# Finer-grained start of the value projection: quartered first token blocks, per-slice weight preparation, four PSUM banks in rotation, and a reordered norm schedule

A Trainium2 kernel in raw Bass, reviewed for correctness before it was run.

## The reference

~~~python
import math
import jax, jax.numpy as jnp
from jax import lax
import numpy as np
D_MODEL = 1024
BATCH = 1
SEQ = 2048
DEPTH = 1
N_MIXERS = 4
BLOCK = 128
EPS = 1e-6
SB_HEADS = 16
SB_HEAD_DIM = D_MODEL // SB_HEADS
SB_WIDTH = SB_HEADS * SB_HEAD_DIM
GM_WIDTH = 2 * D_MODEL
GM_CHUNK = 128
GM_GROUPS = 16
CV_WIDTH = 2 * D_MODEL
CV_KERNEL = 31
FX_HEADS = 16
FX_HEAD_DIM = D_MODEL // FX_HEADS
FX_WIDTH = FX_HEADS * FX_HEAD_DIM
kernel_name = "hybrid_sb_gmlp_conv_fox_trunk"
def _layer_counts():
    return [len(range(kind, DEPTH, N_MIXERS)) for kind in range(N_MIXERS)]
def rmsnorm(x, g):
    xf = x.astype(jnp.float32)
    y = xf * lax.rsqrt(jnp.mean(xf * xf, axis=-1, keepdims=True) + EPS)
    return (y * g.astype(jnp.float32)).astype(x.dtype)
def layernorm(x, g, b):
    xf = x.astype(jnp.float32)
    mu = jnp.mean(xf, axis=-1, keepdims=True)
    xc = xf - mu
    var = jnp.mean(xc * xc, axis=-1, keepdims=True)
    y = xc * lax.rsqrt(var + EPS) * g.astype(jnp.float32) + b.astype(jnp.float32)
    return y.astype(x.dtype)
def stick_breaking_attention(q, k, v):
    B, S, H, Dh = q.shape
    scale = 1.0 / math.sqrt(Dh)
    outs = []
    for t0 in range(0, S, BLOCK):
        kend = t0 + BLOCK
        z = jnp.einsum('bthd,bshd->bhts', q[:, t0:kend], k[:, :kend]).astype(jnp.float32) * scale
        t_idx = t0 + jnp.arange(BLOCK)[:, None]
        s_idx = jnp.arange(kend)[None, :]
        mask = s_idx < t_idx
        log_beta = jax.nn.log_sigmoid(z)
        log_rem = jnp.where(mask, jax.nn.log_sigmoid(-z), 0.0)
        after = lax.cumsum(log_rem, axis=3, reverse=True) - log_rem
        w = jnp.where(mask, jnp.exp(log_beta + after), 0.0)
        outs.append(jnp.einsum('bhts,bshd->bthd', w.astype(v.dtype), v[:, :kend]))
    return jnp.concatenate(outs, axis=1)
def forgetting_attention(q, k, v, log_f):
    B, S, H, Dh = q.shape
    scale = 1.0 / math.sqrt(Dh)
    cum = jnp.cumsum(log_f, axis=1).transpose(0, 2, 1)
    outs = []
    for t0 in range(0, S, BLOCK):
        kend = t0 + BLOCK
        logits = jnp.einsum('bthd,bshd->bhts', q[:, t0:kend], k[:, :kend]).astype(jnp.float32) * scale
        logits = logits + cum[:, :, t0:kend, None] - cum[:, :, None, :kend]
        t_idx = t0 + jnp.arange(BLOCK)[:, None]
        s_idx = jnp.arange(kend)[None, :]
        p = jax.nn.softmax(jnp.where(s_idx <= t_idx, logits, -jnp.inf), axis=-1)
        outs.append(jnp.einsum('bhts,bshd->bthd', p.astype(v.dtype), v[:, :kend]))
    return jnp.concatenate(outs, axis=1)
def mixer_stick_breaking(h, w_in, w_out):
    B, S, _ = h.shape
    proj = jnp.einsum('bsd,de->bse', h, w_in)
    q, k, v, g = jnp.split(proj, 4, axis=-1)
    hs = (B, S, SB_HEADS, SB_HEAD_DIM)
    o = stick_breaking_attention(q.reshape(hs), k.reshape(hs), v.reshape(hs)).reshape(B, S, SB_WIDTH)
    return jnp.einsum('bse,ed->bsd', o * jax.nn.silu(g), w_out)
def mixer_chunked_gmlp(h, w_in, v_ln_g, v_ln_b, w_s, b_s, w_out):
    B, S, _ = h.shape
    proj = jnp.einsum('bsd,de->bse', h, w_in)
    uv, g = proj[..., :2 * GM_WIDTH], proj[..., 2 * GM_WIDTH:]
    uv = jax.nn.gelu(uv)
    u, v = jnp.split(uv, 2, axis=-1)
    v = layernorm(v, v_ln_g, v_ln_b)
    tril = jnp.tril(jnp.ones((GM_CHUNK, GM_CHUNK), w_s.dtype))
    vc = v.reshape(B, S // GM_CHUNK, GM_CHUNK, GM_GROUPS, GM_WIDTH // GM_GROUPS)
    s = jnp.einsum('gts,bnsgc->bntgc', w_s * tril, vc) + b_s.T[None, None, :, :, None]
    o = u * s.reshape(B, S, GM_WIDTH)
    return jnp.einsum('bse,ed->bsd', o * jax.nn.silu(g), w_out)
def mixer_conformer_conv(h, w_in, conv_w, conv_b, ln_g, ln_b, w_out):
    proj = jnp.einsum('bsd,de->bse', h, w_in)
    a, b, g = jnp.split(proj, 3, axis=-1)
    y = a * jax.nn.sigmoid(b)
    y = lax.conv_general_dilated(
        y, conv_w[:, None, :], window_strides=(1,), padding=[(CV_KERNEL - 1, 0)],
        dimension_numbers=('NWC', 'WIO', 'NWC'), feature_group_count=CV_WIDTH) + conv_b
    y = jax.nn.silu(layernorm(y, ln_g, ln_b))
    return jnp.einsum('bse,ed->bsd', y * jax.nn.silu(g), w_out)
def mixer_forgetting(h, w_in, b_f, w_out):
    B, S, _ = h.shape
    proj = jnp.einsum('bsd,de->bse', h, w_in)
    q = proj[..., :FX_WIDTH]
    k = proj[..., FX_WIDTH:2 * FX_WIDTH]
    v = proj[..., 2 * FX_WIDTH:3 * FX_WIDTH]
    g = proj[..., 3 * FX_WIDTH:4 * FX_WIDTH]
    f_logit = proj[..., 4 * FX_WIDTH:].astype(jnp.float32) + b_f.astype(jnp.float32)
    log_f = jax.nn.log_sigmoid(f_logit)
    hs = (B, S, FX_HEADS, FX_HEAD_DIM)
    o = forgetting_attention(q.reshape(hs), k.reshape(hs), v.reshape(hs), log_f).reshape(B, S, FX_WIDTH)
    return jnp.einsum('bse,ed->bsd', o * jax.nn.silu(g), w_out)
def setup_inputs(seed: int = 0) -> dict:
    key = jax.random.key(seed)
    ks = iter(jax.random.split(key, 32))
    nA, nB, nC, nD = _layer_counts()
    f32 = jnp.float32
    def nrm(shape, scale):
        return jax.random.normal(next(ks), shape, f32) * scale
    def gain(n, width):
        return 1.0 + nrm((n, width), 0.02)
    d_in = D_MODEL ** -0.5
    return {
        "x": nrm((BATCH, SEQ, D_MODEL), 1.0),
        "a_norm": gain(nA, D_MODEL),
        "a_w_in": nrm((nA, D_MODEL, 4 * SB_WIDTH), d_in),
        "a_w_out": nrm((nA, SB_WIDTH, D_MODEL), SB_WIDTH ** -0.5),
        "b_norm": gain(nB, D_MODEL),
        "b_w_in": nrm((nB, D_MODEL, 3 * GM_WIDTH), d_in),
        "b_v_ln_g": gain(nB, GM_WIDTH),
        "b_v_ln_b": nrm((nB, GM_WIDTH), 0.02),
        "b_w_s": nrm((nB, GM_GROUPS, GM_CHUNK, GM_CHUNK), GM_CHUNK ** -0.5),
        "b_b_s": 1.0 + nrm((nB, GM_GROUPS, GM_CHUNK), 0.1),
        "b_w_out": nrm((nB, GM_WIDTH, D_MODEL), GM_WIDTH ** -0.5),
        "c_norm": gain(nC, D_MODEL),
        "c_w_in": nrm((nC, D_MODEL, 3 * CV_WIDTH), d_in),
        "c_conv_w": nrm((nC, CV_KERNEL, CV_WIDTH), CV_KERNEL ** -0.5),
        "c_conv_b": nrm((nC, CV_WIDTH), 0.02),
        "c_ln_g": gain(nC, CV_WIDTH),
        "c_ln_b": nrm((nC, CV_WIDTH), 0.02),
        "c_w_out": nrm((nC, CV_WIDTH, D_MODEL), CV_WIDTH ** -0.5),
        "d_norm": gain(nD, D_MODEL),
        "d_w_in": nrm((nD, D_MODEL, 4 * FX_WIDTH + FX_HEADS), d_in),
        "d_b_f": 3.0 + nrm((nD, FX_HEADS), 0.5),
        "d_w_out": nrm((nD, FX_WIDTH, D_MODEL), FX_WIDTH ** -0.5),
        "final_norm": 1.0 + nrm((D_MODEL,), 0.02),
    }
def reference(x, a_norm, a_w_in, a_w_out, b_norm, b_w_in, b_v_ln_g, b_v_ln_b, b_w_s, b_b_s, b_w_out,
              c_norm, c_w_in, c_conv_w, c_conv_b, c_ln_g, c_ln_b, c_w_out,
              d_norm, d_w_in, d_b_f, d_w_out, final_norm):
    for i in range(DEPTH):
        kind, j = i % N_MIXERS, i // N_MIXERS
        if kind == 0:
            x = x + mixer_stick_breaking(rmsnorm(x, a_norm[j]), a_w_in[j], a_w_out[j])
        elif kind == 1:
            x = x + mixer_chunked_gmlp(rmsnorm(x, b_norm[j]), b_w_in[j], b_v_ln_g[j], b_v_ln_b[j],
                                       b_w_s[j], b_b_s[j], b_w_out[j])
        elif kind == 2:
            x = x + mixer_conformer_conv(rmsnorm(x, c_norm[j]), c_w_in[j], c_conv_w[j], c_conv_b[j],
                                         c_ln_g[j], c_ln_b[j], c_w_out[j])
        else:
            x = x + mixer_forgetting(rmsnorm(x, d_norm[j]), d_w_in[j], d_b_f[j], d_w_out[j])
    return rmsnorm(x, final_norm)
_drawn_inputs = setup_inputs
def setup_inputs(seed=0):
    import zlib
    import numpy as np
    out = dict(_drawn_inputs(seed))
    spreads = {}
    factors = {'a_norm': 4.658, 'final_norm': 2.825}
    for name, (base, spread) in spreads.items():
        noise = np.random.default_rng([zlib.crc32(name.encode()), seed]).standard_normal(out[name].shape)
        drawn = base * np.exp(spread * noise) if base else spread * noise
        out[name] = __import__('jax').numpy.asarray(drawn.astype(out[name].dtype))
    for name, factor in factors.items():
        out[name] = (out[name] * factor).astype(out[name].dtype)
    return out
~~~

## The kernel before

This version passed the check below.

Parts that the change does not touch are left out, as marked.

~~~python
import concourse.bass as bass
from concourse import mybir
from contextlib import ExitStack
F32 = mybir.dt.float32
F32R = mybir.dt.float32r
BF16 = mybir.dt.bfloat16
ALU = mybir.AluOpType
ACT = mybir.ActivationFunctionType
P = 128
S = 2048
D = 1024
H = 16
DH = D // H
KT = D // P
NB = S // P
CH = 512
NC = S // CH
CB = CH // P
EPS = 1e-6
Z_SCALE = DH ** -0.5
HD = D // 2
HH = H // 2
GB = 2
GT = GB * P
SCRATCH = 1024
KB = 1024
AT_IDENT = SCRATCH + 128
AT_HT_HI = AT_IDENT + 512
AT_HT_LO = AT_HT_HI + 64 * KB
BASE = AT_HT_LO + 64 * KB
AT_W = [(BASE + 8 * KB * b, BASE + 8 * KB * b + 4 * KB) for b in range(2)]
AT_Y = BASE + 16 * KB
AT_X = BASE + 24 * KB
AT_U = BASE + 32 * KB
AT_RT = BASE + 56 * KB
AT_DV = BASE + 68 * KB
AT_OST = BASE + 80 * KB
AT_A = BASE + 84 * KB
AT_B = BASE + 86 * KB
AT_MASK = BASE + 88 * KB
AT_VT = BASE + 90 * KB
AT_SMALL = AT_VT + 512
AT_WV = [(BASE, BASE + 16 * KB), (BASE + 32 * KB, BASE + 48 * KB)]
AT_XT = [BASE + 64 * KB, BASE + 68 * KB, BASE + 72 * KB]
AT_XROW = [BASE + 76 * KB, BASE + 84 * KB]
AT_VST = AT_OST
AT_JUNK = BASE + 92 * KB
AT_VFIRST = AT_U + 16 * KB
AT_PAIR = BASE + 76 * KB
AT_WSTAGE = [(BASE + a * KB, BASE + b * KB) for a, b in ((16, 24), (20, 28), (84, 76))]
RW = len(AT_WSTAGE)
AT_WO_HI = AT_HT_HI
AT_WO_LO = AT_HT_LO
AT_SLOT = [(AT_HT_HI + 32 * KB, AT_HT_HI + 40 * KB, AT_HT_LO + 32 * KB),
           (AT_HT_HI + 48 * KB, AT_HT_HI + 56 * KB, AT_HT_LO + 48 * KB)]
AT_SLOT += [(BASE + at * KB, BASE + (at + 8) * KB, BASE + (at + 16) * KB) for at in (0, 24, 48)]
AT_XAGAIN = [AT_HT_LO + 40 * KB, AT_HT_LO + 44 * KB, BASE + 72 * KB, BASE + 76 * KB]
AT_NORM_ROW = AT_HT_LO + 56 * KB
# ... lines 59 to 64 left out
QPM = 3 * KT
LAST_G = KT - 2
# ... lines 67 to 84 left out
TILES = column_tiles()
GROUPS = projection_groups()
NT = len(TILES)
NG = len(GROUPS)
GROUP_OF = {(TILES[t][0], TILES[t][1], c): g for g, (t, c) in enumerate(GROUPS)}
FIRST_G = [min(g for g, (t, _) in enumerate(GROUPS) if t == n) for n in range(NT)]
FINAL_G = [max(g for g, (t, _) in enumerate(GROUPS) if t == n) for n in range(NT)]
def stores_through(g):
    return sum(16 if TILES[t][0] == "g" else 32 for t, _ in GROUPS[:g + 1])
GATES_STORED = stores_through(NG - 1)
# ... lines 95 to 97 left out
STEPS = [(h, c, j, r) for h in range(H) for c in range(NC) for j in range(c, NC) for r in range(CB)]
HS = len(STEPS) // H
NS = len(STEPS)
LEAD_SCORES = 9
LEAD_TURN = 2
LEAD_SCAN = 6
RU, RZ, RT, RO, RP = 3, 2, 3, 2, 2
TURN_AFTER = 4
BEFORE = 4
LEAD_FILL = 6
FILL_NUM, FILL_DEN = 677, 200
# ... lines 109 to 116 left out
DONE = [done_step(g) for g in range(NG)]
LOAD_W = {DONE[FINAL_G[t - 2]] + 1: t for t in range(2, NT)}
HI_W = {n + 5: t for n, t in LOAD_W.items()}
LO_W = {n + 7: t for n, t in LOAD_W.items()}
GROUPS_DONE = {n: [g for g in range(BEFORE, NG) if DONE[g] == n] for n in range(-LEAD_SCORES, NS + 8)}
WO_FROM = DONE[GROUP_OF["g", KT - 1, 1]] + 1
WO_AT = {WO_FROM + k: k for k in range(KT)}
def each_head(offsets):
    return {max(HS * h + at, -LEAD_SCORES): (h, j) for h in range(H) for j, at in enumerate(offsets) if h or j > 1}
PAIR_LOAD = each_head((-17, -14, -10, -3))
PAIR_DIF = each_head((-14, -11, -7, 0))
PAIR_HI = each_head((-12, -9, -5, 2))
PAIR_LO = each_head((-10, -7, -3, 4))
TG = S // GT
OUTM = GB * 2 * QPM
RG = len(AT_SLOT)
RX = len(AT_XAGAIN)
SHORT_FROM = DONE[GROUP_OF["g", KT - 1, 2]] + 1
LAST_K_FROM = NS - HS + 4 * CB + 3
REST_FROM = DONE[NG - 1] + 1
PIECE = 2
PIECES = KT // PIECE
PIECE_STEP = [SHORT_FROM + 4, SHORT_FROM + 8, SHORT_FROM + 12, LAST_K_FROM + 4] + [REST_FROM + at for at in (6, 7, 8, 10)]
LAST_PIECE_STEP = PIECE_STEP[-1] + 4
SUM_AT = {n: i for i, n in enumerate(PIECE_STEP)}
GATE_AT = {n + 2: i for i, n in enumerate(PIECE_STEP)}
LOW_AT = {n + 4: i for i, n in enumerate(PIECE_STEP)}
OUT_FROM = REST_FROM
OUT_FILL = 6
# ... lines 146 to 161 left out
CHAIN = 5
def rms_chain(nc, dve, chain, count, mean_sq, root, recip, tmp):
    def link(ins):
        nonlocal count
        ins.then_inc(chain, 1)
        count = count + 1
        dve.wait_ge(chain, count)
    link(nc.vector.reciprocal(recip, root))
    link(nc.vector.tensor_tensor(tmp, recip, recip, ALU.mult))
# ... lines 171 to 174 left out
def all_stages(nc, x, xT, a_norm, w_v, w_qkg, w_out, wo_low_parts, v_dram, qk_hi, qk_lo, g_dram, o_hi, o_lo,
                         final_norm, out):
    with ExitStack() as ctx:
        def sem(name):
            return ctx.enter_context(nc.semaphore(name))
        def sems(name, count):
            return [sem(f"{name}{n}") for n in range(count)]
        ident = place(nc, "ident", [P, P], F32, AT_IDENT)
# ... lines 183 to 191 left out
        vb = [place(nc, f"v_next{n}", [P, CB, DH], F32, AT_PAIR + 2 * KB * n + KB) for n in range(2)]
        junk = place(nc, "square_junk", [P, D], BF16, AT_JUNK)
        norm_col = place(nc, "a_norm_col", [P, KT], F32, AT_SMALL)
        stat = place(nc, "stat", [P, NB, 4], F32, AT_SMALL + 32)
        scale = place(nc, "token_scale", [P, NB], F32, AT_SMALL + 32 + 256)
        zeros = place(nc, "zeros", [H, DH], F32, AT_SMALL + 352)
        v_first = place(nc, "v_first_rows", [NB, D], F32, AT_VFIRST)
        w_hi = [place(nc, f"w_hi{b}", [P, KT, P], F32R, AT_W[b][0]) for b in range(2)]
        w_lo = [place(nc, f"w_lo{b}", [P, KT, P], F32R, AT_W[b][1]) for b in range(2)]
        w_raw = [place(nc, f"w_raw{b}", [P, KT, P], F32, AT_W[b][1]) for b in range(2)]
        made_hi = place(nc, "made_hi", [P, CH], F32R, AT_A)
        made_lo = place(nc, "made_lo", [P, CH], F32R, AT_B)
        k_parts = place(nc, "k_parts", [P, S], F32R, AT_Y)
# ... lines 205 to 229 left out
        def pb(name):
            return ctx.enter_context(nc.psum_tensor(name, [P, CH], F32))
        z_ps = [pb(f"z_ps{n}") for n in range(RZ)]
        t_ps = [pb(f"turn_ps{n}") for n in range(RT)]
        o_ps = pb("o_ps")
        p_ps = [pb(f"proj_ps{n}") for n in range(RP)]
        row_ps = z_ps + t_ps[:2]
        y_ps = [p_ps, z_ps, t_ps[:2], [t_ps[2], o_ps]]
        s_ident = sem("ident_ready")
        s_norm = sem("norm_col_loaded")
        s_x = sems("x_loaded", 2)
        s_xT = sems("xT_loaded", 3)
        s_wnormed = sem("w_raw_times_norm")
        s_wvraw = [sems(f"wv{f}_raw_loaded", 4) for f in range(2)]
        s_wvhi = sem("wv_hi_ready")
        s_wvlo = sem("wv_lo_ready")
        s_sumsq = sem("sum_squares_ready")
        s_mean = sem("mean_square_ready")
        s_root = sem("root_ready")
        s_chain = sem("rms_chain")
        s_row = sem("scale_turned")
        s_scaled = sem("xT_scaled")
        s_hhi = sem("hT_hi_ready")
        s_hlo = sem("hT_lo_ready")
        s_v = sem("v_ready")
        s_vst = sem("v_evacuated")
        s_vout = sems("v_stored", 2)
        s_zero = sem("zero_row_ready")
        s_zrow = sem("zero_row_stored")
# ... lines 259 to 315 left out
        s_laststored = sem("last_columns_stored")
        def block_of(s):
            return s // CB, slice((s % CB) * P, (s % CB + 1) * P)
        def piece_ks(i):
            k = i % PIECES * PIECE
            return slice(k, k + PIECE)
        def y_banks(n):
            return y_ps[max(n - 1, 0) % len(y_ps)]
        def quarter(q):
            return slice(2 * q, 2 * q + 2)
        def v_stored(eng, v):
            eng.wait_ge(s_vout[v % 2], sum(32 if n % NB else 16 for n in range(v % 2, v + 1, 2)))
        def dv_free(eng, h, j):
            if h and j < NC - 1:
                eng.wait_ge(s_dvused, (NC - 1) * (h - 1) + j + 1)
            if h and j == NC - 1:
                eng.wait_ge(s_o, NC * h)
        with nc.Block() as block:
            @block.sync
            def _(sp):
                def load_x(s):
                    if s >= 2:
                        sp.wait_ge(s_sumsq, s - 1)
                    sp.dma_start(xrow[s % 2][:], x[s * P:(s + 1) * P, :]).then_inc(s_x[s % 2], 16)
                def load_xT(n):
                    if n >= 3:
                        sp.wait_ge(s_hlo, n - 2)
                    sp.dma_start(xt[n % 3][:], xT[n % NB]).then_inc(s_xT[n % 3], 16)
                def load_wv(f, q):
                    sp.dma_start(wv_raw[f][:, quarter(q), :], w_v[f, :, quarter(q), :]).then_inc(s_wvraw[f][q], 16)
                def load_pair(h, j):
                    d = NC * h + j
                    if d >= 2:
                        sp.wait_ge(s_dlo, d - 1)
                    blocks = slice(j * CB, (j + 1) * CB)
                    sp.dma_start(va[d % 2][:], v_dram[h, 0:P, blocks, :]).then_inc(s_va[d % 2], 16)
# ... lines 352 to 362 left out
                def store_out_weight(k):
                    rows = slice(k * P, (k + 1) * P)
                    sp.wait_ge(s_wolo, k + 1)
                    sp.dma_start(wo_low_parts[rows, :], as_f32(stage_lo[k % RW][:])).then_inc(s_wost[k % RW], 16)
                def out_weights_stored(k):
                    for n in range(RW):
                        sp.wait_ge(s_wost[n], 16 * len(range(n, k + 1, RW)))
                def load_k(h, j):
                    sp.wait_ge(s_gst, stores_through(GROUP_OF["k", h // 2, j]))
                    if h:
                        sp.wait_ge(s_z, STEPS.index((h - 1, j, j, CB - 1)) + 1)
                    rows, cols = slice(D + h * DH, D + (h + 1) * DH), slice(j * CH, (j + 1) * CH)
                    sp.dma_start(as_f32(k_parts[0:DH, cols]), qk_hi[rows, cols]).then_inc(s_k[j], 16)
                    sp.dma_start(as_f32(k_parts[DH:P, cols]), qk_lo[rows, cols]).then_inc(s_k[j], 16)
                def load_q(h, c):
                    sp.wait_ge(s_gst, stores_through(GROUP_OF["q", h // 2, c]))
# ... lines 379 to 382 left out
                    for tile, top, bottom in ((q_parts, qk_hi, qk_lo), (q_swapped, qk_lo, qk_hi)):
                        sp.dma_start(as_f32(tile[c % 2][0:DH, :]), top[rows, cols]).then_inc(s_q[c % 2], 16)
                        sp.dma_start(as_f32(tile[c % 2][DH:P, :]), bottom[rows, cols]).then_inc(s_q[c % 2], 16)
                def chunk_stored(c):
                    sp.wait_ge(s_oout[c % RO], 32 * ((NC * (H - 1) + c) // RO + 1))
                def load_group(t, k, loaded):
                    rows, cols = slice(k.start * P, k.stop * P), slice(t * GT, (t + 1) * GT)
                    for tile, src in ((oa, o_hi), (ob, o_lo), (gt, g_dram)):
                        sp.dma_start(tile[t % RG][:, k, :], src[rows, cols].rearrange("(k p) t -> p k t", p=P)).then_inc(loaded, 16)
                def load_xy(b):
                    if b >= RX:
                        sp.wait_ge(s_stored[b % RX], 16 * (b // RX))
                    sp.dma_start(xy[b % RX][:], x[b * P:(b + 1) * P, :]).then_inc(s_xy[b % RX], 16)
                load_wv(0, 0)
                sp.dma_start(norm_col[:], a_norm).then_inc(s_norm, 16)
                load_xT(0)
                sp.wait_ge(s_wvraw[0][0], 16)
                load_xT(1)
                load_wv(0, 1)
                load_wv(0, 2)
                load_x(0)
                load_wv(0, 3)
                load_xT(2)
                load_x(1)
                for s in range(3, NB):
                    load_xT(s)
                    load_x(s - 1)
                    if s in (7, 9, 11, 13):
                        load_wv(1, (s - 7) // 2)
                load_x(NB - 1)
                sp.wait_ge(s_zero, 1)
                sp.dma_start(v_dram[:, P, NB - 1, :], zeros[:]).then_inc(s_zrow, 16)
                load_xT(NB)
                load_xT(NB + 1)
                for s in range(NB):
                    if s == 1:
                        sp.wait_ge(s_v, NB)
# ... lines 420 to 515 left out
            def _(pool):
# ... lines 517 to 525 left out
                for t in range(NT):
                    pool.wait_ge(s_wraw[t % 2], 16 * (t // 2 + 1))
                    for k in range(KT):
                        last = nc.gpsimd.tensor_scalar(w_raw[t % 2][:, k, :], w_raw[t % 2][:, k, :], norm_col[:, k:k + 1], None, ALU.mult)
                    last.then_inc(s_wnormed, 1)
                for t in range(2, TG):
                    pool.wait_ge(s_in[t % RG], 48 * (t // RG + 1))
# ... lines 533 to 538 left out
            def _(pe):
                def turn_scale(s):
                    c, tok = block_of(s)
                    pe.wait_ge(s_chain, CHAIN * (s + 1))
                    nc.tensor.transpose(row_ps[c][:, tok], scale[:, s:s + 1].to_broadcast([P, P]), ident[:]).then_inc(s_row, 1)
                def products(v, ks):
                    f, (c, tok) = v // NB, block_of(v % NB)
                    for k in ks:
                        for n, (a, b) in enumerate(((hT_hi, wv_hi[f]), (hT_hi, wv_lo[f]), (hT_lo, wv_hi[f]))):
                            last = nc.tensor.matmul(p_ps[v % 2][:], a[:, c, k, tok], b[:, k, :],
                                                    start=(k == 0 and n == 0), stop=(k == KT - 1 and n == 2))
                    return last
                for q in range(KT // 2):
                    pe.wait_ge(s_wvlo, q + 1)
                    for v in range(2):
                        if q == 0:
                            pe.wait_ge(s_hlo, v + 1)
                        last = products(v, range(2 * q, 2 * q + 2))
                        if q == KT // 2 - 1:
                            last.then_inc(s_v, 1)
                pe.wait_ge(s_ident, 2)
                for v in range(2, 2 * NB):
                    if v < NB:
                        pe.wait_ge(s_hlo, v + 1)
                    if v == NB:
                        pe.wait_ge(s_wvlo, KT)
                    pe.wait_ge(s_vst, v - 1)
                    products(v, range(KT // 2))
                    if TURN_AFTER <= v < NB + TURN_AFTER:
                        turn_scale(v - TURN_AFTER)
                    products(v, range(KT // 2, KT)).then_inc(s_v, 1)
                def project(start, stop):
                    for i in range(start, stop):
                        g, n = i // QPM, i % QPM
                        t, c = GROUPS[g]
                        if n == 0:
                            if g == FIRST_G[t]:
                                pe.wait_ge(s_wlo, t + 1)
                            if t < 2:
                                pe.wait_ge(s_hlo, NB + (c + 1) * CB)
                            if g < RP:
                                pe.wait_ge(s_vst, 2 * NB - RP + g + 1)
                            else:
                                pe.wait_ge(s_plo, g - RP + 1)
# ... lines 583 to 585 left out
                        if n == QPM - 1:
                            last.then_inc(s_p, 1)
                def scores(m):
                    h, c, j, r = STEPS[m]
# ... lines 590 to 599 left out
                    nc.tensor.matmul(out, q_parts[c % 2][:, tau], k_parts[:, sig], start=True, stop=False)
                    nc.tensor.matmul(out, q_swapped[c % 2][:, tau], k_parts[:, sig], start=False, stop=True).then_inc(s_z, 1)
                def turn(m):
                    _, c, j, _ = STEPS[m]
# ... lines 604 to 606 left out
                    for t in range(turn_width(m) // P):
                        lo = t * P if j == c else 0
                        last = nc.tensor.transpose(t_ps[m % RT][:, t * P:(t + 1) * P],
                                                   u_t[unit][t][:, r * P - lo:(r + 1) * P - lo], ident[:])
                    last.then_inc(s_t, 1)
                def weigh(m):
                    h, c, j, r = STEPS[m]
# ... lines 614 to 625 left out
                    elif j == c and r == CB - 1:
                        last.then_inc(s_dvused, 1)
                def put_out(start, stop):
                    for i in range(start, stop):
# ... lines 630 to 645 left out
                        if m == 0 and n >= len(y_ps) + 1:
                            pe.wait_ge(s_res, 2 * (n - len(y_ps)) + f + 1)
                        a, b = ((m_hi, wo_hi), (m_hi, wo_lo), (m_lo, wo_hi))[m % 3]
                        tok = slice(n % GB * P, (n % GB + 1) * P)
                        last = nc.tensor.matmul(y_banks(n)[f][:], a[t % RG][:, k, tok], b[:, k, f * CH:(f + 1) * CH],
                                                start=(m == 0), stop=(m == QPM - 1))
                        if m == QPM - 1:
                            last.then_inc(s_y, 1)
                project(0, filled(-LEAD_SCORES - 1))
                pe.wait_ge(s_vfirst, 16)
                for k in range(KT):
                    last = nc.tensor.transpose(t_ps[2][:, k * NB:(k + 1) * NB], v_first[:, k * P:(k + 1) * P], ident[0:NB, 0:NB])
                last.then_inc(s_vturned, 1)
                for n in range(-LEAD_SCORES, NS):
                    if inside(n + LEAD_SCORES):
# ... lines 661 to 673 left out
            def _(act):
                def square(s):
                    act.wait_ge(s_x[s % 2], 16 * (s // 2 + 1))
                    if s:
                        act.wait_ge(s_sumsq, s)
                    nc.scalar.activation(junk[:], xrow[s % 2][:], ACT.Square, accum_out=stat[:, s, 0:1]).then_inc(s_sumsq, 1)
                def root(s):
                    act.wait_ge(s_mean, s + 1)
                    nc.scalar.activation(stat[:, s, 2:3], stat[:, s, 1:2], ACT.Sqrt).then_inc(s_root, 1)
                def h_hi(n):
                    c, tok = block_of(n % NB)
                    if n < NB:
                        act.wait_ge(s_xT[n % 3], 16 * (n // 3 + 1))
                    else:
                        act.wait_ge(s_scaled, n - NB + 1)
                        act.wait_ge(s_v, n + 1)
                    nc.scalar.activation(hT_hi[:, c, :, tok], xt[n % 3][:], ACT.Copy).then_inc(s_hhi, 1)
                def wv_high(f, q):
                    act.wait_ge(s_wvraw[f][q], 16)
                    for k in range(2 * q, 2 * q + 2):
                        last = nc.scalar.activation(wv_hi[f][:, k, :], wv_raw[f][:, k, :], ACT.Copy, scale=norm_col[:, k:k + 1])
                    last.then_inc(s_wvhi, 1)
                def empty_v(v):
                    f, t = v // NB, v % NB
                    act.wait_ge(s_v, v + 1)
                    if v >= 2:
                        v_stored(act, v - 2)
                    act.wait_ge(s_chain, CHAIN * (t + 1))
                    nc.scalar.activation(vst[v % 2][:], p_ps[v % 2][:], ACT.Copy, scale=scale[:, t:t + 1]).then_inc(s_vst, 1)
                    act.wait_ge(s_vst, v + 1)
                    heads = slice(f * HH, (f + 1) * HH)
                    rows = vst[v % 2][:].rearrange("p (h n) -> p h n", h=HH)
                    act.dma_start(v_dram[heads, 0:P, t, :].rearrange("h p n -> p h n"), rows).then_inc(s_vout[v % 2], 16)
                    if t:
                        act.dma_start(v_dram[heads, P:P + 1, t - 1, :].rearrange("h p n -> p h n"), rows[0:1]).then_inc(s_vout[v % 2], 16)
                def dv_hi(h, j):
                    d = NC * h + j
                    act.wait_ge(s_dif, d + 1)
                    dv_free(act, h, j)
                    nc.scalar.activation(dv_head[:, j * CB:(j + 1) * CB, 0:DH], va[d % 2][:], ACT.Copy).then_inc(s_dhi, 1)
                def weight_hi(t):
                    act.wait_ge(s_wnormed, t + 1)
                    nc.scalar.activation(w_hi[t % 2][:], w_raw[t % 2][:], ACT.Copy).then_inc(s_whi, 1)
                def made_high(g):
                    kind = TILES[GROUPS[g][0]][0]
# ... lines 719 to 721 left out
                    if kind == "g":
                        nc.scalar.activation(as_f32(made_hi[:]), p_ps[g % RP][:], ACT.Sigmoid).then_inc(s_phi, 1)
                    else:
                        nc.scalar.activation(made_hi[:], p_ps[g % RP][:], ACT.Copy).then_inc(s_phi, 1)
                def store_made(g):
                    t, c = GROUPS[g]
# ... lines 728 to 731 left out
                    if kind == "g":
                        act.dma_start(g_dram[row:row + P, cols], as_f32(made_lo[:])).then_inc(s_gst, 16)
                    else:
                        act.dma_start(qk_hi[row:row + P, cols], as_f32(made_hi[:])).then_inc(s_gst, 16)
                        act.dma_start(qk_lo[row:row + P, cols], as_f32(made_lo[:])).then_inc(s_gst, 16)
                def out_weight_hi(k):
                    act.wait_ge(s_woraw[k % RW], 16 * (k // RW + 1))
                    nc.scalar.activation(stage_hi[k % RW][:], stage_raw[k % RW][:], ACT.Copy).then_inc(s_wohi, 1)
                def out_weight_high(k):
                    act.wait_ge(s_woagain[k], 16)
                    nc.scalar.activation(wo_hi[:, k, :], wo_raw[:, k, :], ACT.Copy).then_inc(s_woparts, 1)
                def stick(m):
                    w = CH - score_cols(m)
                    act.wait_ge(s_z, m + 1)
                    nc.scalar.activation(u_t[(m // CB) % RU][STEPS[m][3]][:, 0:w], z_ps[m % RZ][:, 0:w],
                                         ACT.Sigmoid, scale=-Z_SCALE).then_inc(s_u, 1)
                def hi(m):
                    w = turn_width(m)
                    act.wait_ge(s_t, m + 1)
                    nc.scalar.activation(rt_hi[m % RT][:, 0:w], t_ps[m % RT][:, 0:w], ACT.Copy).then_inc(s_hi, 1)
                def empty(e):
                    act.wait_ge(s_o, e + 1)
                    if e >= RO:
                        act.wait_ge(s_oout[e % RO], 32 * (e // RO))
                    nc.scalar.activation(o_st[e % RO][:], o_ps[:], ACT.Copy).then_inc(s_ost, 1)
                def store_o(e):
                    h, c = e // NC, e % NC
                    rows, cols = slice(h * DH, (h + 1) * DH), slice(c * CH, (c + 1) * CH)
                    act.wait_ge(s_ost, e + 1)
                    act.dma_start(o_hi[rows, cols], o_st[e % RO][0:DH, :]).then_inc(s_oout[e % RO], 16)
                    act.dma_start(o_lo[rows, cols], o_st[e % RO][DH:P, :]).then_inc(s_oout[e % RO], 16)
                def piece_start(i):
                    t, k = i // PIECES, piece_ks(i)
                    act.wait_ge(s_psum, i + 1)
                    for j in range(k.start, k.stop):
                        for b in range(GB):
                            part = oa[t][:, j, b * P:(b + 1) * P]
                            first = t * GB + b
                            last = nc.scalar.activation(part, part, ACT.Identity, bias=vT[:, j, first:first + 1])
                    last.then_inc(s_pstart, 1)
                def piece_high(i):
                    t, k = i // PIECES, piece_ks(i)
                    act.wait_ge(s_pgated, i + 1)
                    nc.scalar.activation(m_hi[t][:, k, :], oa[t][:, k, :], ACT.Copy).then_inc(s_phigh, 1)
                def gated_high(t):
                    act.wait_ge(s_gated, t - 1)
                    nc.scalar.activation(m_hi[t % RG][:], oa[t % RG][:], ACT.Copy).then_inc(s_mhi, 1)
                def y_root(n):
                    act.wait_ge(s_ymean, n + 1)
                    nc.scalar.activation(stat2[:, n % RX, 2:3], stat2[:, n % RX, 1:2], ACT.Sqrt).then_inc(s_yroot, 1)
                def finish(n):
                    act.wait_ge(s_res, 2 * n + 2)
# ... lines 784 to 796 left out
                    y_root(n)
                    for f in range(2):
                        cols = slice(f * CH, (f + 1) * CH)
                        act.wait_ge(s_out, n + 1 + f)
                        act.dma_start(out[n * P:(n + 1) * P, cols], xy[n % RX][:, cols]).then_inc(
                            s_stored[n % RX] if f == 0 else s_laststored, 16)
                act.wait_ge(s_norm, 16)
                wv_high(0, 0)
                h_hi(0)
                h_hi(1)
                wv_high(0, 1)
                wv_high(0, 2)
                square(0)
                wv_high(0, 3)
                h_hi(2)
                root(0)
                square(1)
                root(1)
                for s in range(3, NB + 2):
                    if s < NB:
                        h_hi(s)
                    empty_v(s - 3)
                    if s <= NB:
                        square(s - 1)
                        root(s - 1)
                    if s in (9, 11, 13, 15):
                        wv_high(1, (s - 9) // 2)
                empty_v(NB - 1)
                for s in range(NB):
                    empty_v(NB + s)
                    h_hi(NB + s)
                    if s in (7, 9):
                        weight_hi((s - 7) // 2)
# ... lines 830 to 841 left out
                act.wait_ge(s_vturned, 1)
                nc.scalar.activation(vT[:].rearrange("p k b -> p (k b)"), t_ps[2][:, 0:KT * NB], ACT.Copy).then_inc(s_vT, 1)
                for v in range(2 * NB - 2, 2 * NB):
                    v_stored(act, v)
# ... lines 846 to 878 left out
            def _(dve):
                def mean(s):
                    dve.wait_ge(s_sumsq, s + 1)
                    nc.vector.tensor_scalar(stat[:, s, 1:2], stat[:, s, 0:1], 1.0 / D, EPS, ALU.mult, ALU.add).then_inc(s_mean, 1)
                def chain(s):
                    dve.wait_ge(s_root, s + 1)
                    rms_chain(nc, dve, s_chain, CHAIN * s, stat[:, s, 1:2], stat[:, s, 2:3], scale[:, s:s + 1], stat[:, s, 3:4])
                def scaled(s):
                    n = NB + s
                    c, tok = block_of(s)
                    dve.wait_ge(s_xT[n % 3], 16 * (n // 3 + 1))
                    dve.wait_ge(s_row, s + 1)
                    row = row_ps[c][:, tok].unsqueeze(1).to_broadcast([P, KT, P])
                    nc.vector.tensor_tensor(xt[n % 3][:], xt[n % 3][:], row, ALU.mult).then_inc(s_scaled, 1)
                def h_lo(n):
                    c, tok = block_of(n % NB)
                    dve.wait_ge(s_hhi, n + 1)
                    nc.vector.tensor_tensor(hT_lo[:, c, :, tok], xt[n % 3][:], as_f32(hT_hi[:, c, :, tok]),
                                            ALU.subtract).then_inc(s_hlo, 1)
                def wv_low(f, q):
                    dve.wait_ge(s_wvhi, 4 * f + q + 1)
                    for k in range(2 * q, 2 * q + 2):
                        last = nc.vector.scalar_tensor_tensor(wv_lo[f][:, k, :], wv_raw[f][:, k, :], norm_col[:, k:k + 1],
                                                              as_f32(wv_hi[f][:, k, :]), ALU.mult, ALU.subtract)
                    last.then_inc(s_wvlo, 1)
                def dif(h, j):
                    d = NC * h + j
                    dve.wait_ge(s_va[d % 2], 32 * (d // 2 + 1))
                    nc.vector.tensor_tensor(va[d % 2][:], vb[d % 2][:], va[d % 2][:], ALU.subtract).then_inc(s_dif, 1)
                def dv_low(h, j):
                    d = NC * h + j
                    dve.wait_ge(s_dhi, d + 1)
                    blocks = slice(j * CB, (j + 1) * CB)
                    nc.vector.tensor_tensor(dv_head[:, blocks, DH:P], va[d % 2][:], as_f32(dv_head[:, blocks, 0:DH]),
                                            ALU.subtract).then_inc(s_dlo, 1)
                def out_weight_lo(k):
                    dve.wait_ge(s_wohi, k + 1)
                    nc.vector.tensor_tensor(stage_lo[k % RW][:], stage_raw[k % RW][:], as_f32(stage_hi[k % RW][:]),
                                            ALU.subtract).then_inc(s_wolo, 1)
                def weight_lo(t):
                    dve.wait_ge(s_whi, t + 1)
                    nc.vector.tensor_tensor(w_lo[t % 2][:], w_raw[t % 2][:], as_f32(w_hi[t % 2][:]), ALU.subtract).then_inc(s_wlo, 1)
                def made_low(g):
                    kind = TILES[GROUPS[g][0]][0]
                    dve.wait_ge(s_phi, g + 1)
                    if kind == "g":
                        nc.vector.tensor_tensor(as_f32(made_lo[:]), p_ps[g % RP][:], as_f32(made_hi[:]), ALU.mult).then_inc(s_plo, 1)
                    else:
                        nc.vector.tensor_tensor(made_lo[:], p_ps[g % RP][:], as_f32(made_hi[:]), ALU.subtract).then_inc(s_plo, 1)
                def scan(m):
                    _, c, j, r = STEPS[m]
# ... lines 930 to 936 left out
                    dve.wait_ge(s_u, m + 1)
                    nc.vector.tensor_tensor_scan(u, u, other, start, ALU.mult, op).then_inc(s_r, 1)
                def lo(m):
                    w = turn_width(m)
                    dve.wait_ge(s_hi, m + 1)
                    nc.vector.tensor_tensor(rt_lo[m % RT][:, 0:w], t_ps[m % RT][:, 0:w],
                                            as_f32(rt_hi[m % RT][:, 0:w]), ALU.subtract).then_inc(s_lo, 1)
                def piece_sum(i):
                    t, k = i // PIECES, piece_ks(i)
                    dve.wait_ge(s_in[t], 48)
                    if i == PIECES - 1:
                        dve.wait_ge(s_first, 48)
                    nc.vector.tensor_tensor(oa[t][:, k, :], oa[t][:, k, :], ob[t][:, k, :], ALU.add).then_inc(s_psum, 1)
                def piece_gate(i):
                    t, k = i // PIECES, piece_ks(i)
                    dve.wait_ge(s_pstart, i + 1)
                    nc.vector.tensor_tensor(oa[t][:, k, :], oa[t][:, k, :], gt[t][:, k, :], ALU.mult).then_inc(s_pgated, 1)
                def piece_low(i):
                    t, k = i // PIECES, piece_ks(i)
                    dve.wait_ge(s_phigh, i + 1)
                    nc.vector.tensor_tensor(m_lo[t][:, k, :], oa[t][:, k, :], as_f32(m_hi[t][:, k, :]), ALU.subtract).then_inc(s_plow, 1)
                def gated(t):
                    dve.wait_ge(s_start, t - 1)
                    nc.vector.tensor_tensor(oa[t % RG][:], oa[t % RG][:], gt[t % RG][:], ALU.mult).then_inc(s_gated, 1)
                def gated_low(t):
                    dve.wait_ge(s_mhi, t - 1)
                    nc.vector.tensor_tensor(m_lo[t % RG][:], oa[t % RG][:], as_f32(m_hi[t % RG][:]), ALU.subtract).then_inc(s_mlo, 1)
                def residual(n, f):
                    if f == 0:
                        dve.wait_ge(s_xy[n % RX], 16 * (n // RX + 1))
                    dve.wait_ge(s_y, 2 * n + f + 1)
                    cols = slice(f * CH, (f + 1) * CH)
                    nc.vector.tensor_tensor(xy[n % RX][:, cols], y_banks(n)[f][:], xy[n % RX][:, cols], ALU.add).then_inc(s_res, 1)
                def norm_block(n, parts=1):
                    st = stat2[:, n % RX]
                    dve.wait_ge(s_ysq, n + parts)
                    if parts == 2:
                        nc.vector.tensor_tensor(st[:, 0:1], st[:, 0:1], last_sum[:], ALU.add).then_inc(s_ylast, 1)
                        dve.wait_ge(s_ylast, 1)
                    nc.vector.tensor_scalar(st[:, 1:2], st[:, 0:1], 1.0 / D, EPS, ALU.mult, ALU.add).then_inc(s_ymean, 1)
                    dve.wait_ge(s_yroot, n + 1)
                    rms_chain(nc, dve, s_ychain, CHAIN * n, st[:, 1:2], st[:, 2:3], st[:, 3:4], st[:, 0:1])
                    for f in range(parts):
                        cols = slice(f * D // parts, (f + 1) * D // parts)
                        nc.vector.scalar_tensor_tensor(xy[n % RX][:, cols], xy[n % RX][:, cols], st[:, 3:4], norm_row[:, cols],
                                                       ALU.mult, ALU.mult).then_inc(s_out, 1)
                nc.vector.memset(zeros[:], 0.0).then_inc(s_zero, 1)
                wv_low(0, 0)
                h_lo(0)
                h_lo(1)
                wv_low(0, 1)
                wv_low(0, 2)
                mean(0)
                wv_low(0, 3)
                h_lo(2)
                chain(0)
                mean(1)
                chain(1)
                for s in range(3, NB + 2):
                    if s < NB:
                        h_lo(s)
                    if s <= NB:
                        mean(s - 1)
                        chain(s - 1)
                    if s in (9, 11, 13, 15):
                        wv_low(1, (s - 9) // 2)
                scaled(0)
                for s in range(NB):
                    if s + 1 < NB:
                        scaled(s + 1)
                    h_lo(NB + s)
                    if s in (7, 9):
# ... lines 1009 to 1056 left out
def stick_breaking_layer(nc, x, xT, a_norm, w_v, w_qkg, w_out, final_norm, out):
    def scratch(name, shape, dt):
        return nc.dram_tensor(name, shape, dt, kind="Internal").ap()
# ... lines 1060 to 1067 left out
def kernel(**inputs):
# ... lines 1069 to 1085 left out
    args = [nc.dram_tensor(name, a.shape, mybir.dt.from_np(a.dtype), kind="ExternalInput").ap() for name, a in arrays.items()]
    out = nc.dram_tensor("out", (S, D), F32, kind="ExternalOutput").ap()
# ... lines 1088 to 1091 left out
~~~

## The change

The change shortens the kernel's opening, where TensorE waits for the first weights and tokens. The first two token blocks arrive and are split into high and low parts by quarters. The first value-weight half arrives and is split one 128-row slice at a time, so matmuls can begin after a fraction of the loads. Value products rotate over four PSUM banks instead of two, the sum-of-squares work moves one block later, and an early Sqrt on a zero tile brings in the activation table while the loads are in flight.

~~~diff
--- before.py
+++ after.py
@@ -194,8 +194,9 @@
         norm_col = place(nc, "a_norm_col", [P, KT], F32, AT_SMALL)
         stat = place(nc, "stat", [P, NB, 4], F32, AT_SMALL + 32)
         scale = place(nc, "token_scale", [P, NB], F32, AT_SMALL + 32 + 256)
         zeros = place(nc, "zeros", [H, DH], F32, AT_SMALL + 352)
+        none = place(nc, "zeros_first", [H, DH], F32, AT_SMALL + 608)
         v_first = place(nc, "v_first_rows", [NB, D], F32, AT_VFIRST)
         w_hi = [place(nc, f"w_hi{b}", [P, KT, P], F32R, AT_W[b][0]) for b in range(2)]
         w_lo = [place(nc, f"w_lo{b}", [P, KT, P], F32R, AT_W[b][1]) for b in range(2)]
         w_raw = [place(nc, f"w_raw{b}", [P, KT, P], F32, AT_W[b][1]) for b in range(2)]
@@ -233,23 +234,27 @@
         t_ps = [pb(f"turn_ps{n}") for n in range(RT)]
         o_ps = pb("o_ps")
         p_ps = [pb(f"proj_ps{n}") for n in range(RP)]
         row_ps = z_ps + t_ps[:2]
+        v_ps = p_ps + [t_ps[2], o_ps]
         y_ps = [p_ps, z_ps, t_ps[:2], [t_ps[2], o_ps]]
         s_ident = sem("ident_ready")
         s_norm = sem("norm_col_loaded")
         s_x = sems("x_loaded", 2)
         s_xT = sems("xT_loaded", 3)
+        s_xTq = [sems(f"xT{b}_quarter_loaded", 4) for b in range(2)]
         s_wnormed = sem("w_raw_times_norm")
-        s_wvraw = [sems(f"wv{f}_raw_loaded", 4) for f in range(2)]
+        s_wvraw = [sems("wv0_raw_loaded", KT), sems("wv1_raw_loaded", 4)]
         s_wvhi = sem("wv_hi_ready")
         s_wvlo = sem("wv_lo_ready")
         s_sumsq = sem("sum_squares_ready")
         s_mean = sem("mean_square_ready")
         s_root = sem("root_ready")
         s_chain = sem("rms_chain")
         s_row = sem("scale_turned")
         s_scaled = sem("xT_scaled")
+        s_qhi = sem("first_quarters_hi_ready")
+        s_qlo = sem("first_quarters_lo_ready")
         s_hhi = sem("hT_hi_ready")
         s_hlo = sem("hT_lo_ready")
         s_v = sem("v_ready")
         s_vst = sem("v_evacuated")
@@ -322,8 +327,10 @@
         def y_banks(n):
             return y_ps[max(n - 1, 0) % len(y_ps)]
         def quarter(q):
             return slice(2 * q, 2 * q + 2)
+        def loads_of_xT(n):
+            return n // 3 + (1 if n % 3 == 2 else 0)
         def v_stored(eng, v):
             eng.wait_ge(s_vout[v % 2], sum(32 if n % NB else 16 for n in range(v % 2, v + 1, 2)))
         def dv_free(eng, h, j):
             if h and j < NC - 1:
@@ -340,10 +347,14 @@
                 def load_xT(n):
                     if n >= 3:
                         sp.wait_ge(s_hlo, n - 2)
                     sp.dma_start(xt[n % 3][:], xT[n % NB]).then_inc(s_xT[n % 3], 16)
-                def load_wv(f, q):
-                    sp.dma_start(wv_raw[f][:, quarter(q), :], w_v[f, :, quarter(q), :]).then_inc(s_wvraw[f][q], 16)
+                def load_first(b, q):
+                    sp.dma_start(xt[b][:, quarter(q), :], xT[b][:, quarter(q), :]).then_inc(s_xTq[b][q], 16)
+                def load_wv_first(k):
+                    sp.dma_start(wv_raw[0][:, k, :], w_v[0, :, k, :]).then_inc(s_wvraw[0][k], 16)
+                def load_wv_second(q):
+                    sp.dma_start(wv_raw[1][:, quarter(q), :], w_v[1, :, quarter(q), :]).then_inc(s_wvraw[1][q], 16)
                 def load_pair(h, j):
                     d = NC * h + j
                     if d >= 2:
                         sp.wait_ge(s_dlo, d - 1)
@@ -392,26 +403,28 @@
                 def load_xy(b):
                     if b >= RX:
                         sp.wait_ge(s_stored[b % RX], 16 * (b // RX))
                     sp.dma_start(xy[b % RX][:], x[b * P:(b + 1) * P, :]).then_inc(s_xy[b % RX], 16)
-                load_wv(0, 0)
+                load_wv_first(0)
                 sp.dma_start(norm_col[:], a_norm).then_inc(s_norm, 16)
-                load_xT(0)
-                sp.wait_ge(s_wvraw[0][0], 16)
-                load_xT(1)
-                load_wv(0, 1)
-                load_wv(0, 2)
+                load_first(0, 0)
+                load_wv_first(1)
+                load_first(1, 0)
+                for q in range(1, KT // 2):
+                    load_wv_first(2 * q)
+                    load_first(0, q)
+                    load_wv_first(2 * q + 1)
+                    load_first(1, q)
+                load_xT(2)
                 load_x(0)
-                load_wv(0, 3)
-                load_xT(2)
-                load_x(1)
                 for s in range(3, NB):
                     load_xT(s)
-                    load_x(s - 1)
+                    load_x(s - 2)
                     if s in (7, 9, 11, 13):
-                        load_wv(1, (s - 7) // 2)
+                        load_wv_second((s - 7) // 2)
+                load_x(NB - 2)
                 load_x(NB - 1)
-                sp.wait_ge(s_zero, 1)
+                sp.wait_ge(s_zero, 2)
                 sp.dma_start(v_dram[:, P, NB - 1, :], zeros[:]).then_inc(s_zrow, 16)
                 load_xT(NB)
                 load_xT(NB + 1)
                 for s in range(NB):
@@ -544,26 +557,31 @@
                 def products(v, ks):
                     f, (c, tok) = v // NB, block_of(v % NB)
                     for k in ks:
                         for n, (a, b) in enumerate(((hT_hi, wv_hi[f]), (hT_hi, wv_lo[f]), (hT_lo, wv_hi[f]))):
-                            last = nc.tensor.matmul(p_ps[v % 2][:], a[:, c, k, tok], b[:, k, :],
+                            last = nc.tensor.matmul(v_ps[v % len(v_ps)][:], a[:, c, k, tok], b[:, k, :],
                                                     start=(k == 0 and n == 0), stop=(k == KT - 1 and n == 2))
                     return last
                 for q in range(KT // 2):
-                    pe.wait_ge(s_wvlo, q + 1)
                     for v in range(2):
-                        if q == 0:
+                        if q == KT // 2 - 1:
                             pe.wait_ge(s_hlo, v + 1)
-                        last = products(v, range(2 * q, 2 * q + 2))
+                        else:
+                            pe.wait_ge(s_qlo, 2 * q + v + 1)
+                        for k in range(2 * q, 2 * q + 2):
+                            if v == 0:
+                                pe.wait_ge(s_wvlo, k + 1)
+                            last = products(v, [k])
                         if q == KT // 2 - 1:
                             last.then_inc(s_v, 1)
                 pe.wait_ge(s_ident, 2)
                 for v in range(2, 2 * NB):
                     if v < NB:
                         pe.wait_ge(s_hlo, v + 1)
                     if v == NB:
-                        pe.wait_ge(s_wvlo, KT)
-                    pe.wait_ge(s_vst, v - 1)
+                        pe.wait_ge(s_wvlo, 2 * KT)
+                    if v >= len(v_ps):
+                        pe.wait_ge(s_vst, v - len(v_ps) + 1)
                     products(v, range(KT // 2))
                     if TURN_AFTER <= v < NB + TURN_AFTER:
                         turn_scale(v - TURN_AFTER)
                     products(v, range(KT // 2, KT)).then_inc(s_v, 1)
@@ -682,25 +700,28 @@
                     nc.scalar.activation(stat[:, s, 2:3], stat[:, s, 1:2], ACT.Sqrt).then_inc(s_root, 1)
                 def h_hi(n):
                     c, tok = block_of(n % NB)
                     if n < NB:
-                        act.wait_ge(s_xT[n % 3], 16 * (n // 3 + 1))
+                        act.wait_ge(s_xT[n % 3], 16 * loads_of_xT(n))
                     else:
                         act.wait_ge(s_scaled, n - NB + 1)
                         act.wait_ge(s_v, n + 1)
                     nc.scalar.activation(hT_hi[:, c, :, tok], xt[n % 3][:], ACT.Copy).then_inc(s_hhi, 1)
-                def wv_high(f, q):
-                    act.wait_ge(s_wvraw[f][q], 16)
-                    for k in range(2 * q, 2 * q + 2):
-                        last = nc.scalar.activation(wv_hi[f][:, k, :], wv_raw[f][:, k, :], ACT.Copy, scale=norm_col[:, k:k + 1])
-                    last.then_inc(s_wvhi, 1)
+                def first_hi(b, q):
+                    c, tok = block_of(b)
+                    act.wait_ge(s_xTq[b][q], 16)
+                    nc.scalar.activation(hT_hi[:, c, quarter(q), tok], xt[b][:, quarter(q), :],
+                                         ACT.Copy).then_inc(s_hhi if q == KT // 2 - 1 else s_qhi, 1)
+                def wv_high(f, k):
+                    act.wait_ge(s_wvraw[f][k if f == 0 else k // 2], 16)
+                    nc.scalar.activation(wv_hi[f][:, k, :], wv_raw[f][:, k, :], ACT.Copy, scale=norm_col[:, k:k + 1]).then_inc(s_wvhi, 1)
                 def empty_v(v):
                     f, t = v // NB, v % NB
                     act.wait_ge(s_v, v + 1)
                     if v >= 2:
                         v_stored(act, v - 2)
                     act.wait_ge(s_chain, CHAIN * (t + 1))
-                    nc.scalar.activation(vst[v % 2][:], p_ps[v % 2][:], ACT.Copy, scale=scale[:, t:t + 1]).then_inc(s_vst, 1)
+                    nc.scalar.activation(vst[v % 2][:], v_ps[v % len(v_ps)][:], ACT.Copy, scale=scale[:, t:t + 1]).then_inc(s_vst, 1)
                     act.wait_ge(s_vst, v + 1)
                     heads = slice(f * HH, (f + 1) * HH)
                     rows = vst[v % 2][:].rearrange("p (h n) -> p h n", h=HH)
                     act.dma_start(v_dram[heads, 0:P, t, :].rearrange("h p n -> p h n"), rows).then_inc(s_vout[v % 2], 16)
@@ -799,29 +820,27 @@
                         cols = slice(f * CH, (f + 1) * CH)
                         act.wait_ge(s_out, n + 1 + f)
                         act.dma_start(out[n * P:(n + 1) * P, cols], xy[n % RX][:, cols]).then_inc(
                             s_stored[n % RX] if f == 0 else s_laststored, 16)
+                act.wait_ge(s_zero, 1)
+                nc.scalar.activation(zeros[:], none[:], ACT.Sqrt).then_inc(s_zero, 1)
                 act.wait_ge(s_norm, 16)
-                wv_high(0, 0)
-                h_hi(0)
-                h_hi(1)
-                wv_high(0, 1)
-                wv_high(0, 2)
+                for q in range(KT // 2):
+                    for b in range(2):
+                        wv_high(0, 2 * q + b)
+                        first_hi(b, q)
+                h_hi(2)
                 square(0)
-                wv_high(0, 3)
-                h_hi(2)
                 root(0)
-                square(1)
-                root(1)
                 for s in range(3, NB + 2):
                     if s < NB:
                         h_hi(s)
+                    square(s - 2)
+                    root(s - 2)
                     empty_v(s - 3)
-                    if s <= NB:
-                        square(s - 1)
-                        root(s - 1)
                     if s in (9, 11, 13, 15):
-                        wv_high(1, (s - 9) // 2)
+                        for k in range(s - 9, s - 7):
+                            wv_high(1, k)
                 empty_v(NB - 1)
                 for s in range(NB):
                     empty_v(NB + s)
                     h_hi(NB + s)
@@ -885,23 +904,27 @@
                     rms_chain(nc, dve, s_chain, CHAIN * s, stat[:, s, 1:2], stat[:, s, 2:3], scale[:, s:s + 1], stat[:, s, 3:4])
                 def scaled(s):
                     n = NB + s
                     c, tok = block_of(s)
-                    dve.wait_ge(s_xT[n % 3], 16 * (n // 3 + 1))
+                    dve.wait_ge(s_xT[n % 3], 16 * loads_of_xT(n))
                     dve.wait_ge(s_row, s + 1)
                     row = row_ps[c][:, tok].unsqueeze(1).to_broadcast([P, KT, P])
                     nc.vector.tensor_tensor(xt[n % 3][:], xt[n % 3][:], row, ALU.mult).then_inc(s_scaled, 1)
                 def h_lo(n):
                     c, tok = block_of(n % NB)
                     dve.wait_ge(s_hhi, n + 1)
                     nc.vector.tensor_tensor(hT_lo[:, c, :, tok], xt[n % 3][:], as_f32(hT_hi[:, c, :, tok]),
                                             ALU.subtract).then_inc(s_hlo, 1)
-                def wv_low(f, q):
-                    dve.wait_ge(s_wvhi, 4 * f + q + 1)
-                    for k in range(2 * q, 2 * q + 2):
-                        last = nc.vector.scalar_tensor_tensor(wv_lo[f][:, k, :], wv_raw[f][:, k, :], norm_col[:, k:k + 1],
-                                                              as_f32(wv_hi[f][:, k, :]), ALU.mult, ALU.subtract)
-                    last.then_inc(s_wvlo, 1)
+                def first_lo(b, q):
+                    c, tok = block_of(b)
+                    last = q == KT // 2 - 1
+                    dve.wait_ge(s_hhi if last else s_qhi, b + 1 if last else 2 * q + b + 1)
+                    nc.vector.tensor_tensor(hT_lo[:, c, quarter(q), tok], xt[b][:, quarter(q), :],
+                                            as_f32(hT_hi[:, c, quarter(q), tok]), ALU.subtract).then_inc(s_hlo if last else s_qlo, 1)
+                def wv_low(f, k):
+                    dve.wait_ge(s_wvhi, KT * f + k + 1)
+                    nc.vector.scalar_tensor_tensor(wv_lo[f][:, k, :], wv_raw[f][:, k, :], norm_col[:, k:k + 1],
+                                                   as_f32(wv_hi[f][:, k, :]), ALU.mult, ALU.subtract).then_inc(s_wvlo, 1)
                 def dif(h, j):
                     d = NC * h + j
                     dve.wait_ge(s_va[d % 2], 32 * (d // 2 + 1))
                     nc.vector.tensor_tensor(va[d % 2][:], vb[d % 2][:], va[d % 2][:], ALU.subtract).then_inc(s_dif, 1)
@@ -979,28 +1002,24 @@
                     for f in range(parts):
                         cols = slice(f * D // parts, (f + 1) * D // parts)
                         nc.vector.scalar_tensor_tensor(xy[n % RX][:, cols], xy[n % RX][:, cols], st[:, 3:4], norm_row[:, cols],
                                                        ALU.mult, ALU.mult).then_inc(s_out, 1)
-                nc.vector.memset(zeros[:], 0.0).then_inc(s_zero, 1)
-                wv_low(0, 0)
-                h_lo(0)
-                h_lo(1)
-                wv_low(0, 1)
-                wv_low(0, 2)
+                nc.vector.memset(none[:], 0.0).then_inc(s_zero, 1)
+                for q in range(KT // 2):
+                    for b in range(2):
+                        wv_low(0, 2 * q + b)
+                        first_lo(b, q)
+                h_lo(2)
                 mean(0)
-                wv_low(0, 3)
-                h_lo(2)
                 chain(0)
-                mean(1)
-                chain(1)
                 for s in range(3, NB + 2):
                     if s < NB:
                         h_lo(s)
-                    if s <= NB:
-                        mean(s - 1)
-                        chain(s - 1)
+                    mean(s - 2)
+                    chain(s - 2)
                     if s in (9, 11, 13, 15):
-                        wv_low(1, (s - 9) // 2)
+                        for k in range(s - 9, s - 7):
+                            wv_low(1, k)
                 scaled(0)
                 for s in range(NB):
                     if s + 1 < NB:
                         scaled(s + 1)
~~~

## The check

The check is the build for the chip, then a run in the instruction-level simulator with its race detector on. The run must end, and the outputs must be finite and agree with the reference within bounds. The ways it can end:

A. it passes
B. a data race: two accesses to the same memory (SBUF, PSUM or DRAM) that nothing orders, a PSUM bank conflict among them
C. a semaphore race: a wait that different increments can meet, or an increment or clear that is not ordered with a wait and can change what the wait sees
D. deadlock or hang: instructions wait on each other for ever, whether the build finds the cycle, the simulator stops, or the run times out
E. NaN or inf turns up in an output or on the way
F. wrong values: finite, but they differ from the reference by more than the check allows
G. a read of memory that was never written or still holds another tile's data, or an access out of bounds
H. the build refuses the kernel: no space, an operand or instruction that the hardware rules do not allow, or a check of the builder such as low-precision accumulation
I. the chip stops the program with an error

## The review, before the run

**PSUM rotation.** `v_ps = p_ps + [t_ps[2], o_ps]` does not overlap `row_ps = z_ps + t_ps[:2]`, so scale transposes and value products stay in separate banks. Product v reuses the bank of v-4. The wait `pe.wait_ge(s_vst, v - len(v_ps) + 1)` asks for v-3 evacuations, which is exactly through v-4. v=2 and v=3 open fresh banks. Each group begins with `start=True`.

At hand-over, the last users are v=28 and 29 (`p_ps`), 30 (`t_ps[2]`) and 31 (`o_ps`). `project` waits for `2 * NB - RP + g + 1`, so 31 for g=0 and 32 for g=1. The `v_first` transposes into `t_ps[2]` follow those waits and `s_vfirst`. `weigh` into `o_ps` comes later still.

**Row banks read by VectorE.** `scaled(0)` reads `z_ps[0]`, so `turn_scale(1..3)` must be finished. VectorE reaches it after `chain(15)`, hence after `root(15)`. ScalarE issues that at s=17, after `empty_v(13)` at s=16, which waited for `s_v` ≥ 14. TensorE has then finished v=13 and `turn_scale(9)`, so both `z_ps` banks are complete. `scaled(8)` follows `h_lo(22)`, hence `s_v` ≥ 23, which is past the last transpose at v=19.

**Quarter counts.** For q<3, `first_hi` and `first_lo` bring `s_qhi` and `s_qlo` to 2q+b+1, the values waited for. At q=3 they raise `s_hhi` and `s_hlo` to b+1, so `h_hi(2)` and `h_lo(2)` give 3. Each total is still 32. TensorE's `s_qlo` wait also covers the high part, because `first_lo` waited for it.

**xT slots.** Slots 0 and 1 take their first contents through `s_xTq`, so their `s_xT` counts are one lower. `loads_of_xT` gives n=2→1, 3→1, 4→1, 5→2, 16→5, 17→6 and 18→6, matching the loads issued per slot. Overwriting slot 0 at n=3 waits for `s_hlo` ≥ 1. That follows all four quarters of block 0 on VectorE and, through `s_qhi`/`s_hhi`, ScalarE's reads.

**Weight slices.** `s_wvraw[0]` has eight semaphores, one load each; `s_wvraw[1][k // 2]` keeps four. `s_wvhi` and `s_wvlo` now reach 16, and the visible waits follow: `KT * f + k + 1`, `k + 1`, and `2 * KT` at v=16. The loops over `range(s - 9, s - 7)` at s=9, 11, 13 and 15 cover k=0..7 once. For v=1 in the opening loop, TensorE has already waited for the same slices at v=0.

**Norm schedule.** `square`, `root`, `mean` and `chain` run for 0, then s-2 = 1..15, in order, so `CHAIN * s` counting holds. `empty_v(s-3)` needs `chain(s-3)`, produced one iteration earlier. `load_x(s-2)` waits for `square(s-4)`, which protects the two row buffers; the last two loads come after the loop.

**Deadlock.** SP at iteration s needs `h_lo(s-3)` and `square(s-4)`. ScalarE at s needs that iteration's loads and VectorE's `mean(s-2)`. TensorE at v=s-3 needs `chain(s-7)` and the evacuation of s-7. Every dependence points backward or to an earlier item of the same iteration, so there is no cycle.

**Zero tile.** VectorE writes `none` and raises `s_zero` to 1. ScalarE waits for 1, writes `zeros` and raises it to 2; SP waits for 2. ScalarE's own increment follows its wait, so no other increment can satisfy the first wait. Sqrt of zero is zero.

**Memory.** `none` occupies AT_SMALL+608..864. AT_SMALL is BASE+90.5 KiB, so it ends below `AT_JUNK` at BASE+92 KiB. It starts where `zeros` ends.

**Races and numerics.** Slices of `hT_hi` and `hT_lo` for different blocks interleave, but the earlier version relied on the same disjointness. The rounding and subtraction are unchanged, and accumulation order within each product is the same.

**Least trusted.** The omitted placements could put a tile live at start-up at AT_SMALL+608. An omitted wait on `s_wvlo`, `s_wvhi` or `s_zero` could still use the old scale. The visible reuse of weight memory is gated by `s_v`, not by those counters. The fourteen extra semaphores appear affordable.

A 0.88, B 0.04, C 0.02, D 0.02, E 0.005, F 0.01, G 0.01, H 0.01, I 0.005.

Forecast: A

## The result

The version passed the check. It also gave the right result on a Trainium2 chip.

## Which parts matter

Each of these was run through the same check:

- the change without its part at lines 889 to 1002 (from `dve.wait_ge(s_xT[n % 3], 16 * (n // 3 + 1))`) of the kernel before: read memory that it had not written, or went out of bounds ("RuntimeError: Attempt to read data for sbuf tensor zeros_first_74 (id: 31) accessed memory that's uninitialized")

## Why

**Zero tile.** This is the one place that a run decides. VectorE runs `nc.vector.memset(none[:], 0.0).then_inc(s_zero, 1)`. ScalarE waits for `s_zero` at 1, runs `nc.scalar.activation(zeros[:], none[:], ACT.Sqrt).then_inc(s_zero, 1)`, and SP stores `zeros` only after `sp.wait_ge(s_zero, 2)`.

With the VectorE part left out, the old `nc.vector.memset(zeros[:], 0.0)` still raised `s_zero` to 1. ScalarE's wait passed and it read a `none` that nothing had written. The tool stopped on `zeros_first_74`, "accessed memory that's uninitialized". The count was right while the tile behind it was wrong.

**Token slots.** Blocks 0 and 1 now arrive through `s_xTq`, so `s_xT[0]` and `s_xT[1]` each count one load fewer. `loads_of_xT` gives 1 for blocks 2, 3 and 4, 5 for block 16 and 6 for block 17, which equals the loads issued per slot.

The old formula would ask 32 of slot 0 for block 3, where only 16 has come. ScalarE's `h_hi(3)` would then wait for the load of block 6. That load waits for `s_hlo` at 4, which VectorE raises in `h_lo(3)`, behind `h_hi(3)`. That would be a deadlock (not run).

**Quarter counts.** `first_hi` and `first_lo` raise `s_qhi` and `s_qlo` for the first three quarters and `s_hhi` and `s_hlo` for the last. The last quarters of blocks 0 and 1 leave `s_hlo` at 2, so `h_lo(2)` makes it 3. SP's `sp.wait_ge(s_hlo, n - 2)` therefore keeps its meaning. Raising `s_hlo` at every quarter would let SP overwrite a slot still being read (not run).

**Four banks.** Products and evacuation both use `v_ps[v % len(v_ps)]`. The wait `pe.wait_ge(s_vst, v - len(v_ps) + 1)` demands v-3 evacuations, which includes product v-4, the last user of the bank. One less would let TensorE write a bank that ScalarE may still be reading (not run).

The banks added are `t_ps[2]` and `o_ps`, outside `row_ps = z_ps + t_ps[:2]`, so `turn_scale` never lands in a running sum. Products 0 and 1 interleave their accumulation, but in two different banks.

**Hand-over.** Product 30 uses `t_ps[2]` and product 31 uses `o_ps`. `project` waits for `2 * NB - RP + g + 1`, which is 31 evacuations for group 0 and 32 for group 1, before the later users. The body of `filled`, which says how many groups `project` covers before them, and part of `weigh` are left out, and the pass stands in for them.

**Weight slices.** `s_wvhi` and `s_wvlo` now count 16 slices. The waits moved with them: `KT * f + k + 1` on VectorE, and `k + 1` and `2 * KT` on TensorE. Keeping `KT` at v=16 would let the second half start after the first half's eight slices (not run).

**Not settled.** The run with the part left out stopped at its first fault, so it says nothing of the old `scaled` wait or the old slice counts it also restored. No run isolates the bank rotation, the quarter counts or the later norm schedule. No timing is shown, so whether the opening became shorter is not known.

## On a chip

The version also gave the right result on a Trainium2 chip, so no difference between simulator and chip is known here. The Trainium skill's page "PSUM — Partial Sum Buffer" says the hardware does not hold back two engines that meet in one bank and quadrant but reports an error, so the rotation rests on the `s_v` and `s_vst` waits at whatever timing the chip has. Nothing shown says how often the chip was run, or whether its Sqrt of zero is exactly zero rather than small enough to pass.

## The review in hindsight

The review was right. Its deciding step was to count each re-granulated semaphore afresh: `loads_of_xT` against the loads per slot, `s_qhi`/`s_hhi` against the quarters, sixteen slices for `s_wvlo`, and the bank distance in `v - len(v_ps) + 1`. It also closed the order in which VectorE reads `row_ps`, through `root(15)` and `empty_v(13)`, which the later norm schedule could have loosened.

On the zero tile it traced the handshake 1, then 2, correctly. The run without the VectorE part shows how much hangs on that handshake: a raise of `s_zero` by a write to `zeros` satisfies the same wait while `none` stays unwritten. The review argued from who can raise the semaphore and did say that VectorE writes `none`, so this is no gap.

The places it trusted least, a clash at AT_SMALL+608 with a left-out tile and a left-out wait on the old scale, did not show in the check. One small weakness is that it called the fourteen extra semaphores affordable without a base count. That count lies in lines left out.

## What to carry to other kernels

When a semaphore is kept but its producer moves to another tile, check which tile each increment stands for as well as the count; the run with a part left out passed its wait and read memory that nothing had written. When loads or preparation steps are split finer, or some of them move to new semaphores, recount every wait on the old ones over all trips. When a PSUM rotation grows, check that write, read and wait use the same modulus, and that no added bank has another user, reader or writer, during the rotation or hands over before its last read.
